# Start of the gated-linear-attention recurrence: order of the initial-state loads, the hand-over semaphores between the vector, scalar, tensor and sync engines, and small name clean-ups

A Trainium2 kernel in raw Bass, reviewed for correctness before it was run.

## The reference

~~~python
import jax, jax.numpy as jnp
from jax import lax
import numpy as np
D_MODEL = 1024
BATCH = 1
SEQ = 256
DEPTH = 1
DEC_BATCH = 1
DEC_SEQ = 2048
PAST_LEN = 512
GRID_W = 64
N_HEADS_GLA = 4
HEAD_DK = 128
HEAD_DV = 256
GLA_KDIM = N_HEADS_GLA * HEAD_DK
GLA_VDIM = N_HEADS_GLA * HEAD_DV
GATE_RANK = 16
GATE_NORM = 16.0
CHUNK = 64
N_FGROUPS = 4
FGROUP_CH = 128
FOURIER_DIM = N_FGROUPS * FGROUP_CH
ROPE_BASE = 10000.0
EPS = 1e-6
IN_DIM = 2 * GLA_KDIM + 2 * GLA_VDIM + 2 * GATE_RANK + 2 * FOURIER_DIM + 2 * D_MODEL
kernel_name = "hybrid_gla_fnet_diffusion_step"
def _rmsnorm(x, g):
    xf = x.astype(jnp.float32)
    xf = xf * lax.rsqrt(jnp.mean(xf * xf, axis=-1, keepdims=True) + EPS)
    return xf.astype(x.dtype) * g
def _grid_rope(n_tokens):
    rows = n_tokens // GRID_W
    r = jnp.repeat(jnp.arange(rows), GRID_W).astype(jnp.float32)
    col = jnp.tile(jnp.arange(GRID_W), rows).astype(jnp.float32)
    n_freq = HEAD_DK // 4
    freqs = ROPE_BASE ** (-jnp.arange(n_freq, dtype=jnp.float32) / n_freq)
    ang = jnp.concatenate([r[:, None] * freqs, col[:, None] * freqs], axis=-1)
    return jnp.cos(ang), jnp.sin(ang)
def _apply_rope(x, cos, sin):
    B, T, H, Dk = x.shape
    nf = Dk // 4
    xr = x.reshape(B, T, H, 2, 2, nf)
    x1, x2 = xr[..., 0, :], xr[..., 1, :]
    c = cos.reshape(T, 2, nf)[None, :, None].astype(x.dtype)
    s = sin.reshape(T, 2, nf)[None, :, None].astype(x.dtype)
    out = jnp.stack([x1 * c - x2 * s, x2 * c + x1 * s], axis=-2)
    return out.reshape(B, T, H, Dk)
def _gla_scan(q, k, v, g, s0):
    B, T, H, Dk = q.shape
    Dv = v.shape[-1]
    n = T // CHUNK
    f32 = jnp.float32
    qc = q.astype(f32).reshape(B, n, CHUNK, H, Dk)
    kc = k.astype(f32).reshape(B, n, CHUNK, H, Dk)
    vc = v.astype(f32).reshape(B, n, CHUNK, H, Dv)
    bc = jnp.cumsum(g.astype(f32).reshape(B, n, CHUNK, H, Dk), axis=2)
    b_last = bc[:, :, -1]
    q_dec = qc * jnp.exp(bc)
    k_inv = kc * jnp.exp(-bc)
    mask = jnp.tril(jnp.ones((CHUNK, CHUNK), dtype=bool))
    scores = jnp.where(mask, jnp.einsum('bnihd,bnjhd->bnhij', q_dec, k_inv), 0.0)
    o_intra = jnp.einsum('bnhij,bnjhe->bnihe', scores, vc)
    k_to_end = kc * jnp.exp(b_last[:, :, None] - bc)
    d_state = jnp.einsum('bnjhd,bnjhe->bnhde', k_to_end, vc)
    decay = jnp.exp(b_last)
    def step(s, inp):
        dec, ds = inp
        return dec[..., None] * s + ds, s
    s_final, s_prev = lax.scan(step, s0.astype(f32),
                               (jnp.moveaxis(decay, 1, 0), jnp.moveaxis(d_state, 1, 0)))
    s_prev = jnp.moveaxis(s_prev, 0, 1)
    o_inter = jnp.einsum('bnihd,bnhde->bnihe', q_dec, s_prev)
    o = (o_intra + o_inter).reshape(B, T, H, Dv)
    return o, s_final
def _layer(x, cond, s_f0, s_b0, rope, w_ada, b_ada, norm_g, w_in, w_af, b_af, w_ab, b_ab,
           gla_norm_g, w_four, w_proj_a, w_proj_b, w_out):
    B, T, _ = x.shape
    ada = jax.nn.silu(cond) @ w_ada + b_ada
    shift, scale, gate = jnp.split(ada, 3, axis=-1)
    h = _rmsnorm(x, norm_g) * (1 + scale[:, None]) + shift[:, None]
    z = h @ w_in
    sizes = (GLA_KDIM, GLA_KDIM, GLA_VDIM, GLA_VDIM, GATE_RANK, GATE_RANK,
             FOURIER_DIM, FOURIER_DIM, D_MODEL, D_MODEL)
    idx = [int(i) for i in np.cumsum(sizes)[:-1]]
    q, k, v, gate_a, r_f, r_b, u, gate_b, mg_a, mg_b = jnp.split(z, idx, axis=-1)
    q = q.reshape(B, T, N_HEADS_GLA, HEAD_DK)
    k = k.reshape(B, T, N_HEADS_GLA, HEAD_DK)
    v = v.reshape(B, T, N_HEADS_GLA, HEAD_DV)
    if rope is not None:
        q = _apply_rope(q, rope[0], rope[1])
        k = _apply_rope(k, rope[0], rope[1])
    q = q * (HEAD_DK ** -0.5)
    g_f = (jax.nn.log_sigmoid((r_f @ w_af + b_af).astype(jnp.float32)) / GATE_NORM).reshape(B, T, N_HEADS_GLA, HEAD_DK)
    g_b = (jax.nn.log_sigmoid((r_b @ w_ab + b_ab).astype(jnp.float32)) / GATE_NORM).reshape(B, T, N_HEADS_GLA, HEAD_DK)
    o_f, s_f = _gla_scan(q, k, v, g_f, s_f0)
    o_b, s_b = _gla_scan(q[:, ::-1], k[:, ::-1], v[:, ::-1], g_b[:, ::-1], s_b0)
    o = (o_f + o_b[:, ::-1]).astype(x.dtype)
    o = _rmsnorm(o, gla_norm_g).reshape(B, T, GLA_VDIM) * jax.nn.silu(gate_a)
    y_a = o @ w_proj_a
    uf = u.reshape(B, T, N_FGROUPS, FGROUP_CH).astype(jnp.float32)
    four = jnp.real(jnp.fft.fft2(uf, axes=(1, 3), norm="ortho")).astype(x.dtype)
    four = jnp.einsum('btgc,gcd->btgd', four, w_four).reshape(B, T, FOURIER_DIM) * jax.nn.silu(gate_b)
    y_b = four @ w_proj_b
    merged = jax.nn.sigmoid(mg_a) * y_a + jax.nn.sigmoid(mg_b) * y_b
    x = x + gate[:, None] * (merged @ w_out)
    return x, s_f, s_b
def setup_inputs(seed: int = 0) -> dict:
    key = jax.random.key(seed)
    ks = jax.random.split(key, 24)
    f32 = jnp.float32
    nrm = lambda k, shape, s: jax.random.normal(k, shape, f32) * s
    st_shape = (DEC_BATCH, DEPTH, N_HEADS_GLA, HEAD_DK, HEAD_DV)
    return {
        "x_prompt": nrm(ks[0], (BATCH, SEQ, D_MODEL), 1.0),
        "x_sample": nrm(ks[1], (DEC_BATCH, DEC_SEQ, D_MODEL), 1.0),
        "state_gla_fwd": nrm(ks[2], st_shape, 1.0),
        "state_gla_bwd": nrm(ks[3], st_shape, 1.0),
        "c": nrm(ks[4], (DEC_BATCH, D_MODEL), 1.0),
        "c_ctx": nrm(ks[5], (D_MODEL,), 1.0),
        "w_ada": nrm(ks[6], (DEPTH, D_MODEL, 3 * D_MODEL), 0.5 * D_MODEL ** -0.5),
        "b_ada": nrm(ks[7], (DEPTH, 3 * D_MODEL), 0.02),
        "norm_g": 1.0 + nrm(ks[8], (DEPTH, D_MODEL), 0.02),
        "w_in": nrm(ks[9], (DEPTH, D_MODEL, IN_DIM), D_MODEL ** -0.5),
        "w_alpha_fwd": nrm(ks[10], (DEPTH, GATE_RANK, GLA_KDIM), GATE_RANK ** -0.5),
        "b_alpha_fwd": nrm(ks[11], (DEPTH, GLA_KDIM), 0.02),
        "w_alpha_bwd": nrm(ks[12], (DEPTH, GATE_RANK, GLA_KDIM), GATE_RANK ** -0.5),
        "b_alpha_bwd": nrm(ks[13], (DEPTH, GLA_KDIM), 0.02),
        "gla_norm_g": 1.0 + nrm(ks[14], (DEPTH, HEAD_DV), 0.02),
        "w_four": nrm(ks[15], (DEPTH, N_FGROUPS, FGROUP_CH, FGROUP_CH), FGROUP_CH ** -0.5),
        "w_proj_a": nrm(ks[16], (DEPTH, GLA_VDIM, D_MODEL), GLA_VDIM ** -0.5),
        "w_proj_b": nrm(ks[17], (DEPTH, FOURIER_DIM, D_MODEL), FOURIER_DIM ** -0.5),
        "w_out": nrm(ks[18], (DEPTH, D_MODEL, D_MODEL), D_MODEL ** -0.5),
        "final_norm_g": 1.0 + nrm(ks[19], (D_MODEL,), 0.02),
    }
def reference(x_prompt, x_sample, state_gla_fwd, state_gla_bwd, c, c_ctx, w_ada, b_ada, norm_g,
              w_in, w_alpha_fwd, b_alpha_fwd, w_alpha_bwd, b_alpha_bwd, gla_norm_g, w_four,
              w_proj_a, w_proj_b, w_out, final_norm_g):
    b_p = x_prompt.shape[0]
    rope = _grid_rope(x_sample.shape[1])
    hp, hs = x_prompt, x_sample
    new_f, new_b = [], []
    for l in range(DEPTH):
        params = (w_ada[l], b_ada[l], norm_g[l], w_in[l], w_alpha_fwd[l], b_alpha_fwd[l],
                  w_alpha_bwd[l], b_alpha_bwd[l], gla_norm_g[l], w_four[l], w_proj_a[l],
                  w_proj_b[l], w_out[l])
        zeros = jnp.zeros((b_p, N_HEADS_GLA, HEAD_DK, HEAD_DV), jnp.float32)
        hp, sf, sb = _layer(hp, c_ctx[None, :], zeros, zeros, None, *params)
        new_f.append(sf.astype(x_prompt.dtype))
        new_b.append(sb.astype(x_prompt.dtype))
        hs, _, _ = _layer(hs, c, state_gla_fwd[:, l], state_gla_bwd[:, l], rope, *params)
    y_prompt = _rmsnorm(hp, final_norm_g)
    y_sample = _rmsnorm(hs, final_norm_g)
    new_state_fwd = jnp.stack(new_f, axis=1)
    new_state_bwd = jnp.stack(new_b, axis=1)
    return (y_prompt, y_sample, new_state_fwd, new_state_bwd)
_drawn_inputs = setup_inputs
def setup_inputs(seed=0):
    import zlib
    import numpy as np
    out = dict(_drawn_inputs(seed))
    spreads = {}
    factors = {'state_gla_fwd': 8.0,
     'state_gla_bwd': 8.0,
     'b_alpha_fwd': 5.591,
     'b_alpha_bwd': 5.597,
     'gla_norm_g': 8.0,
     'final_norm_g': 2.835}
    for name, (base, spread) in spreads.items():
        noise = np.random.default_rng([zlib.crc32(name.encode()), seed]).standard_normal(out[name].shape)
        drawn = base * np.exp(spread * noise) if base else spread * noise
        out[name] = __import__('jax').numpy.asarray(drawn.astype(out[name].dtype))
    for name, factor in factors.items():
        out[name] = (out[name] * factor).astype(out[name].dtype)
    return out
~~~

## The kernel before

This version passed the check below.

Parts that the change does not touch are left out, as marked.

~~~python
from contextlib import ExitStack
import numpy as np
import concourse.bass as bass
from concourse import mybir
F32 = mybir.dt.float32
F32R = mybir.dt.float32r
BF16 = mybir.dt.bfloat16
U32 = mybir.dt.uint32
ALU = mybir.AluOpType
ACT = mybir.ActivationFunctionType
P = 128
D = 1024
KT = D // P
LAT, CTX = 2048, 256
TOK = LAT + CTX
NT = TOK // P
LT = LAT // P
HEADS, DK, DV = 4, 128, 256
BLOCKS = [(0, 512), (512, 512), (1024, 512), (1536, 512), (2048, 256)]
NB = len(BLOCKS)
RANK = 16
GATE_NORM = 16.0
EPS = 1e-6
GROUPS = 4
N1 = 16
RB = 384
KA = KT + GROUPS
MB = 256
NM = TOK // MB
UNITS = 49
C_COND, C_NG, C_BADA, C_GG, C_BAF, C_BAB, C_ALL = 0, 16, 24, 48, 50, 54, 58
K_ID, K_UP, K_DW, K_ONE, K_ALL = 0, 128, 256, 384, 512
def build(nc, io, scratch):
    q_dram = scratch("qk_dram", [8, P, TOK])
    v_dram = scratch("v_dram", [4, P, NT, DV])
    e_dram = scratch("e_dram", [4, P, 2, 2, TOK])
    qk_dec = scratch("qk_dec", [8, P, 2, TOK])
    ga_dram = scratch("ga_dram", [8, P, TOK])
    u_dram = scratch("u_dram", [4, P, TOK])
    gb_dram = scratch("gb_dram", [4, P, TOK])
    mg_dram = scratch("mg_dram", [16, P, TOK])
    og_dram = scratch("og_dram", [8, P, TOK])
    gate_dram = scratch("gate_dram", [2, D])
    me_dram = scratch("me_dram", [8, P, TOK])
    ctx = ExitStack()
    with ctx:
        base = (nc.sbuf_base + 31) // 32 * 32
        end = nc.sbuf_usable_end
        class Region:
            def __init__(self, start):
                self.at = start
# ... lines 52 to 57 left out
        def sem(name):
            return ctx.enter_context(nc.semaphore(name))
        bank = [ctx.enter_context(nc.psum_tensor(f"bank{n}", [P, 512], F32)) for n in range(8)]
# ... lines 61 to 156 left out
        TERMS = [("b", c) for c in [*range(LT - 1, 0, -1), NT - 1, LT]] + [("f", c) for c in range(NT) if c != LT - 1]
        term = {t: j for j, t in enumerate(TERMS)}
        NTERM = len(TERMS)
        B_TERMS = LT + 1
# ... lines 161 to 261 left out
        A_QK = NB
        A_V = A_QK + 8 * NB
        A_GA = A_V + 4 * NT
        A_END = A_GA + 32 * NB
        SECTIONS = ((ga_dram, ACT.Silu, 0, 4), (u_dram, ACT.Copy, 8, 2), (gb_dram, ACT.Silu, 12, 2),
                    (mg_dram, ACT.Sigmoid, 16, 8))
        LOW_POOL = range(2, KA, 3)
        LOW_DVE = (2, 5)
# ... lines 270 to 272 left out
        R_BANK = (6, 7, 0, 1, 2)
# ... lines 274 to 279 left out
        Z_ORDER = [0, 1, 2, 3] + [4 * a + n for n in range(4) for a in (2, 3, 1)] + list(range(LT, NT))
# ... lines 281 to 309 left out
        def _(sp):
            sp.dma_start(consts[:, :], io["consts"]).then_inc(s_const, 16)
            at = 0
            for name, n in (("c", 8), ("c_ctx", 8), ("norm_g", 8), ("b_ada", 24), ("gla_norm_g", 2),
                            ("b_alpha_fwd", 4), ("b_alpha_bwd", 4)):
                sp.dma_start(h32[0][at:at + n, 0:P], io[name]).then_inc(s_rows, 16)
                at += n
            def x_block(b):
# ... lines 318 to 322 left out
            def ada_columns(n):
                sp.dma_start(wada[n % 2 if n < 4 else 0][:, :, :], io["w_ada"][n]).then_inc(s_wada[n % 2], 16)
            ada_columns(0)
            ada_columns(1)
# ... lines 327 to 335 left out
            ada_columns(5)
            sp.dma_start(w_raw[:, 1, :, :], io["w_in"][0]).then_inc(s_wraw[1], 16)
            for n in range(2):
                sp.wait_ge(s_gr, n + 1)
# ... lines 340 to 343 left out
            sp.wait_ge(s_grst, 32)
            sp.dma_start(w_raw[:, 0, :, :], io["w_in"][1]).then_inc(s_wraw[0], 16)
            sp.wait_ge(s_xt, KT * NB)
            sp.wait_ge(s_hhi, KT * NB)
# ... lines 348 to 354 left out
            for copy in range(3):
                p = 2 * RANK * copy
                sp.dma_start(walp_raw[p:p + RANK, 0:4, :], io["w_alpha_fwd"]).then_inc(s_wal, 16)
                sp.dma_start(walp_raw[p + RANK:p + 2 * RANK, 4:8, :], io["w_alpha_bwd"]).then_inc(s_wal, 16)
            def load_after(slot, n):
                sp.wait_ge(s_wlo, n + 1)
# ... lines 361 to 376 left out
            with sp.Fori(0, HEADS) as head:
                for u in range(2):
                    load_after(u, 9 + 2 * head + u)
                for g in range(NT // 3):
                    sp.wait_ge(s_ev, A_V + NT * head + 3 * g + 3)
                    sp.dma_start(v_dram[bass.ds(head, 1), :, 3 * g:3 * g + 3, :].rearrange("o p t c -> p (o t) c"),
                                 stage_v(g % 3)).then_inc(s_vst[g % 3], 16)
            sp.wait_ge(s_est, 16 * 8 * NB)
            for b in range(NB):
                sp.wait_ge(s_st[b], 16 * 8)
            R_STORE = {4: 0, 6: 1, 10: 2, 12: 3, 15: 4, 17: 5}
            R_LOAD = {0: 0, 1: 1, 5: 2, 7: 3, 11: 4, 13: 5}
            for dst, _, m0, pairs in SECTIONS:
                def rotate(i, at):
                    unit = m0 // 4 + i
                    sign = int(m0 >= 16)
                    if at in R_STORE:
                        x = R_STORE[at]
                        sp.wait_ge(s_rprod, 6 * unit + x + 1)
                        sp.dma_start(qk_dec[bass.ds(unit, 1), :, :, x * RB:(x + 1) * RB].rearrange("o p d n -> p (o d) n"),
                                     dec_in[:, x % 2, :, :]).then_inc(s_rst[x % 2], 16)
                    if at in R_LOAD:
                        x = R_LOAD[at]
                        slot, got, tok = x % 2, s_rld[x % 2], slice(x * RB, (x + 1) * RB)
                        src = q_dram[bass.ds(unit, 1), :, tok].rearrange("o p n -> p (o n)")
                        sp.wait_ge(s_rst[slot], 16 * (3 * unit + x // 2))
                        for h in range(2):
                            sp.dma_start(x_rot[64 * h:64 * h + 64, slot, 1, :], src[64 * (1 - h):64 * (1 - h) + 64, :]
                                         ).then_inc(got, 16)
                        sp.dma_start(x_rot[:, slot, 0, :], src).then_inc(got, 16)
                        sp.dma_start(dec_in[:, slot, :, :], e_dram[bass.ds(unit - 4 * sign, 1), :, sign, :, tok]
                                     .rearrange("o p d n -> p (o d) n")).then_inc(got, 16)
                        sp.dma_start(rope[:, slot, :, :], io["rope"][:, :, tok]).then_inc(got, 16)
                def store_four(i, final):
                    for u in range(4):
                        m = m0 + 4 * i + u
                        if not final or u < 2:
                            load_after(u % 2, 17 + m)
                        for b, (t0, n) in enumerate(BLOCKS):
                            sp.wait_ge(s_ev, A_GA + NB * m + b + 1)
                            sp.dma_start(dst[bass.ds(4 * i + u, 1), :, t0:t0 + n].rearrange("o p n -> p (o n)"),
                                         stage_b(b)).then_inc(s_st[b], 16)
                            rotate(i, NB * u + b)
                            if final and (u, b) == (3, 3):
                                for n in range(2):
                                    sp.wait_ge(s_rst[n], 16 * 24)
                                sp.dma_start(kk[0][:, 1, :], qk_dec[4, :, 1]).then_inc(s_kl[0], 16)
                final = dst is mg_dram
                with sp.Fori(0, pairs // 2 - final) as i:
                    store_four(i, False)
                if final:
                    store_four(pairs // 2 - 1, True)
            for b in range(NB):
                sp.wait_ge(s_st[b], 16 * 40)
            sp.wait_ge(s_mm, A_END)
            for g in range(3):
                sp.wait_ge(s_vst[g], 16 * 2 * HEADS)
            def load_head(head):
                n = head % 2
                if head:
                    sp.dma_start(kk[n][:, 1, :], qk_dec[4 + head, :, 1]).then_inc(s_kl[n], 16)
                for a, z in (((12, 16), (0, 12), (16, NT)) if n == 0 else ((0, NT),)):
                    sp.dma_start(v_ld[n][:, a:z, :], v_dram[head, :, a:z]).then_inc(s_v12 if a == 12 else s_vl[n], 16)
                    if head == 0 and a == 12:
                        for d, name in enumerate(("state_fwd", "state_bwd")):
                            sp.dma_start(s0[:, d, :, :], io[name].rearrange("h p c -> p h c")).then_inc(s_s0, 16)
                        sp.wait_ge(s_v12, 16)
                        sp.wait_ge(s_s0, 32)
                sp.dma_start(kk[n][:, 0, :], qk_dec[4 + head, :, 0]).then_inc(s_ql[n], 16)
                sp.dma_start(qd[n][:, :, :], qk_dec[head]).then_inc(s_ql[n], 16)
                sp.dma_start(ga_ld[n][:, :, :], ga_dram[2 * head:2 * head + 2].rearrange("e p n -> p e n")).then_inc(s_gl[n], 16)
            load_head(0)
            for head in range(HEADS):
                if head == HEADS - 1:
                    sp.wait_ge(s_gt, NT * head)
                    for g in range(GROUPS):
                        sp.dma_start(uf[:, g, :], u_dram[g]).then_inc(s_u, 16)
                    sp.dma_start(w4[:, :, :], io["w_four"]).then_inc(s_ctab, 16)
                    sp.dma_start(dft[:, :, :, :], io["dft"]).then_inc(s_ftab, 16)
                    sp.wait_ge(s_facn, 2)
                    sp.dma_start(chan[:, :, :], io["chan"]).then_inc(s_ctab, 16)
                if head + 1 < HEADS:
                    if head:
                        sp.wait_ge(s_gt, NT * head)
                    else:
                        sp.wait_ge(s_ql[0], 32)
                    load_head(head + 1)
                for b, (t0, n) in enumerate(BLOCKS):
                    sp.wait_ge(s_gt, NT * head + (t0 + n) // P)
                    sp.dma_start(og_dram[2 * head:2 * head + 2, :, t0:t0 + n].rearrange("e p n -> p e n"),
                                 og[:, b % 2, :, 0:n]).then_inc(s_ogst[b % 2], 16)
                sp.wait_ge(s_pu, NTERM * head + NTERM)
                sp.dma_start(io["new_fwd"][head], fin[:, head % 2, 0, :]).then_inc(s_fst, 16)
                sp.dma_start(io["new_bwd"][head], fin[:, head % 2, 1, :]).then_inc(s_fst, 16)
            sp.wait_ge(s_ogst[0], 16 * 3 * HEADS)
            sp.wait_ge(s_ogst[1], 16 * 2 * HEADS)
            sp.wait_ge(s_fst, 16 * 2 * HEADS)
            sp.dma_start(dft_c[:, :, :, :], io["dft_c"]).then_inc(s_ftab, 16)
            sp.wait_ge(s_zm, NT)
            for g in range(GROUPS):
                sp.dma_start(uf[:, g, :], gb_dram[g]).then_inc(s_gb, 16)
            def load_og(b, half):
                k = slice(4 * half, 4 * half + 4)
                t0 = b * MB if isinstance(b, int) else bass.ds(b * MB, MB)
                src = og_dram[k, :, b * MB:b * MB + MB] if isinstance(b, int) else og_dram[k, :, t0]
                sp.dma_start(og_ld[:, k, :], src.rearrange("k p n -> p k n")).then_inc(s_og[half], 16)
            def load_mg(b, j):
                rows = mg_dram[:, :, :].rearrange("(a j) p n -> j p a n", a=2)[j]
                src = rows[:, :, b * MB:b * MB + MB] if isinstance(b, int) else rows[:, :, bass.ds(b * MB, MB)]
                sp.dma_start(mg_ld[:, j % 4, :, :], src).then_inc(s_mg[j % 4], 16)
            for m in range(KA // 2):
                if m in (0, 2):
                    sp.wait_ge(s_l4, m // 2 + 1)
                if m >= 3:
                    done = [k for k in range(2 * m - 4)]
                    sp.wait_ge(s_pwl, sum(k not in LOW_POOL for k in done))
                    sp.wait_ge(s_pwp, sum(k in LOW_POOL for k in done))
                w, k = (io["w_proj_a"], 2 * m) if 2 * m < KT else (io["w_proj_b"], 2 * m - KT)
                sp.dma_start(pw_raw[:, 2 * m % 6:2 * m % 6 + 2, :], w[k:k + 2].rearrange("k p c -> p k c")
                             ).then_inc(s_pwr[m % 3], 16)
# ... lines 497 to 531 left out
            sp.wait_ge(s_y, 8 * NM)
            sp.dma_start(fng[:, :], io["final_norm_g"].to_broadcast([P, D])).then_inc(s_row3, 16)
            sp.dma_start(gate_b[:, :], io["b_gate"].to_broadcast([P, D])).then_inc(s_row3, 16)
            for r in range(2):
                sp.dma_start(res_gate[:, r, :], gate_dram[r:r + 1].to_broadcast([P, D])).then_inc(s_row3, 16)
            for j in range(4):
                sp.wait_ge(s_mest[j], 16 * 2 * NM)
            for u in range(2):
                sp.dma_start(x_in[:, u, :], io["x"][u * P:u * P + P, :]).then_inc(s_xin[u], 16)
            def out_block(b, final):
                if not final:
                    sp.wait_ge(s_ml, b + 1)
                    load_me(b + 1)
                for u in range(2):
                    if not final:
                        sp.wait_ge(s_add, 2 * b + u + 1)
                        sp.dma_start(x_in[:, u, :], io["x"][bass.ds((2 * b + u + 2) * P, P), :]).then_inc(s_xin[u], 16)
                for u in range(2):
                    sp.wait_ge(s_yn, 2 * b + u + 1)
# ... lines 551 to 622 left out
        def _(act):
# ... lines 624 to 703 left out
            act.activation(fac[:, :, :, :], tf[:, :, :, :], ACT.Exp, scale=1.0 / GATE_NORM).then_inc(s_fac, 1)
            act.activation(mid_e[:, :, :, :].rearrange("p d h c -> p (d h) c"), mid[:, :, :], ACT.Exp, scale=1.0 / GATE_NORM).then_inc(s_fac, 1)
            def act_head(head, n, i):
                def k_out(j):
# ... lines 708 to 710 left out
                def term_out(j):
# ... lines 712 to 714 left out
                    act.activation(ds_t[:, j % 2, :], bank[4 + j % 2][:, 0:DV], ACT.Copy,
                                   scale=fac_now[:, 0 if way == "f" else 1, n, c:c + 1]).then_inc(s_dt, 1)
                act.wait_ge(s_facn, i + 1)
                k_out(0)
                for j in range(B_TERMS):
# ... lines 720 to 770 left out
            def high_block(b, slot):
                if not isinstance(b, int):
                    act.wait_ge(s_y, 8 * (b - 1))
                for half in range(2):
                    k = slice(4 * half, 4 * half + 4)
                    high(s_og[half], in_hi[slot][:, k, :], og_ld[:, k, :], 16 * (b + 1), s_ih)
                act.activation(in_hi[slot][:, KT:KA, :], uf[:, :, bass.ds(b * MB, MB)], ACT.Copy).then_inc(s_ih, 1)
            act.wait_ge(s_fo, 17)
            high_block(0, 0)
# ... lines 780 to 811 left out
        def _(dve):
# ... lines 813 to 820 left out
            def normalise(b, s):
                x = x_tile(b, s)
                dve.tensor_scalar(x, x, rs0[:, s:s + 1], None, ALU.mult).then_inc(s_xn, 1)
            roots(0)
            for t in range(4):
# ... lines 826 to 899 left out
            for sec in range(2):
                with dve.Fori(0, 2) as i:
                    for u in range(2):
                        unit = 4 * sec + 2 * i + u
                        if u == 0:
                            dve.wait_ge(s_g, NB * unit)
                            dve.wait_ge(s_gabs, NB * unit)
                            dve.tensor_copy(walp_now[:, :, :], walp[:, bass.ds(unit, 2), :])
                            dve.tensor_copy(balp_now[:, :], cols[:, bass.ds(C_BAF + unit, 2)]).then_inc(s_now, 1)
                            dve.wait_ge(s_now, 2 * sec + i + 1)
                        dve.wait_ge(s_mm, A_QK + NB * unit)
                        split(1 - u, unit + 2, 2 * sec + i + 2)
                        for b, (t0, n) in enumerate(BLOCKS):
# ... lines 913 to 929 left out
                            mt, lt = (64, 0) if sec else (63, 127)
                            dve.tensor_copy(mid[:, bass.ds(unit, 1), t:t + chunks].rearrange("p o c -> p (o c)"), cc[:, :, mt])
                            dve.tensor_copy(last[:, bass.ds(unit, 1), t:t + chunks].rearrange("p o c -> p (o c)"), cc[:, :, lt])
                            dve.wait_ge(s_dec, 2 * e)
                            dve.tensor_tensor(bcs[:, 0:n].rearrange("p (c t) -> p c t", t=P), cc,
# ... lines 935 to 946 left out
            for _, _, m0, pairs in SECTIONS:
                def split_pair(i, final):
                    for u in range(2):
                        m = m0 + 2 * i + u
                        if final and u:
                            continue
                        dve.wait_ge(s_mm, A_GA + NB * m)
                        split(1 - u, 18 + m, 10 + m0 // 2 + i)
                final = m0 == 16
                with dve.Fori(0, pairs - final) as i:
                    split_pair(i, False)
                if final:
                    split_pair(pairs - 1, True)
            dve.wait_ge(s_mm, A_END)
            dve.wait_ge(s_ev, A_END)
            md = mid[:, :, :].rearrange("p (d h) c -> p d h c", d=2)
            dve.tensor_tensor(tf[:, :, :, :].rearrange("p d h c -> p (d h) c"), last[:, :, :], mid[:, :, :],
                              ALU.subtract).then_inc(s_tf, 1)
            dve.memset(pb[:, NT - 1, :], 0.0)
            dve.wait_ge(s_tf, 1)
            for n, (d, a, z) in enumerate(((0, 0, LT - 1), (0, LT, NT - 1), (1, 1, LT), (1, LT + 1, NT))):
                step = 1 if d == 0 else -1
                ins = dve.tensor_tensor(tf[:, d, :, a:z], tf[:, d, :, a:z], md[:, d, :, a + step:z + step], ALU.add)
            ins.then_inc(s_tf, 2)
            dve.wait_ge(s_fac, 2)
            dve.wait_ge(s_s0, 32)
            def dve_head(head, n):
                def update(j):
                    way, c = TERMS[j]
                    if way == "b":
                        old, d = state_b(n, c), 1
                        new = fin[:, n, 1, :] if c == LT else pb[:, c - 1, :]
                        if c == LT and n == 0:
                            dve.wait_ge(s_fst, fin_stored)
                        if 0 < c < LT:
                            dve.wait_ge(s_o, NT * head)
                    else:
                        old, d = state_f(n, c), 0
                        new = fin[:, n, 0, :] if c == NT - 1 else pf[:, (c + 1) % 2, :]
                        dve.wait_ge(s_o, NT * head + c)
                    dve.wait_ge(s_pu, NTERM * head + j)
                    dve.wait_ge(s_dt, NTERM * head + j + 1)
                    dve.scalar_tensor_tensor(new, old, fac_now[:, d, n, c:c + 1], ds_t[:, j % 2, :],
                                             ALU.mult, ALU.add).then_inc(s_pu, 1)
                def combine_backward(c):
                    dve.wait_ge(s_o, NT * head + max(c - 1, 0))
                    dve.wait_ge(s_sc, NT * head + c + 1)
# ... lines 994 to 1014 left out
                combine_forward(0)
                for c in range(NT):
                    if c + 1 < NT:
                        combine_backward(c + 1)
                        backward_in_place(c + 1)
                    if ("f", c) in term:
                        update(term["f", c])
                    else:
                        dve.memset(pad[:, :], 0.0)
                    if c + 1 < NT:
                        combine_forward(c + 1)
                    if c == 1:
                        dve.wait_ge(s_gl[n], gate_loads)
                    if c:
                        gate(c - 1)
                gate(NT - 1)
            with dve.Fori(0, HEADS // 2) as i:
                gate_loads, fin_stored = 16 * (i + 1), 64 * i
                dve.wait_ge(s_o, 2 * NT * i)
                dve.wait_ge(s_pu, 2 * NTERM * i)
                dve.tensor_copy(fac_now[:, :, :, :], fac[:, :, bass.ds(2 * i, 2), :])
                dve.tensor_copy(mid_now[:, :, :, :], mid_e[:, :, bass.ds(2 * i, 2), :])
                dve.tensor_copy(first[:, :, :, :].rearrange("p n d c -> p d n c"), s0[:, :, bass.ds(2 * i, 2), :]
                                ).then_inc(s_facn, 1)
                dve.wait_ge(s_facn, i + 1)
                for n in range(2):
                    for d, c in ((0, 0), (1, LT - 1)):
                        ins = dve.tensor_scalar(first[:, n, d, :], first[:, n, d, :], mid_now[:, d, n, c:c + 1], None, ALU.mult)
                ins.then_inc(s_p0, 1)
                dve.wait_ge(s_p0, i + 1)
                for n in range(2):
                    dve_head(2 * i + n, n)
            def twiddle(n):
                dve.wait_ge(s_tw, n)
                for c in range(1, 4):
                    sn = float(np.sin(2 * np.pi * n * c / N1))
                    z, o = zb[:, 4 * c + n, :, :], sb[:, 4 * c + n, :, :]
                    dve.scalar_tensor_tensor(o[:, 0, :], z[:, 1, :], sn, o[:, 0, :], ALU.mult, ALU.add)
                    ins = dve.scalar_tensor_tensor(o[:, 1, :], z[:, 0, :], -sn, o[:, 1, :], ALU.mult, ALU.add)
                ins.then_inc(s_twd, 1)
            def second(c):
                sums(dve, [sb[:, 4 * c + n, :, :] for n in range(4)], [zb[:, 4 * c + n, :, :] for n in range(4)]).then_inc(s_l3, 1)
                dve.wait_ge(s_l3, c + 1)
                turns(dve, [zb[:, 4 * c + n, :, :] for n in range(4)], [sb[:, 4 * c + d, :, :] for d in range(4)]).then_inc(s_l4, 1)
            def gate_latents(c):
                for d in range(4):
                    dve.wait_ge(s_f, 4 * c + d + 1)
                    y = uf[:, :, 0:LAT].rearrange("p g (k s) -> p g s k", s=N1)[:, :, c + 4 * d, :]
                    dve.tensor_tensor(y, bank[4 * (c % 2) + d][:, :].rearrange("p (g k) -> p g k", g=4), y, ALU.mult).then_inc(s_fo, 1)
            dve.wait_ge(s_z, 4)
            second(0)
# ... lines 1066 to 1090 left out
            def low_block(b, slot):
                for half in range(2):
                    k = slice(4 * half, 4 * half + 4)
                    low(in_lo[slot][:, k, :], og_ld[:, k, :], in_hi[slot][:, k, :], s_ih, 3 * b + half + 1, s_il)
                low(in_lo[slot][:, KT:KA, :], uf[:, :, bass.ds(b * MB, MB)], in_hi[slot][:, KT:KA, :], s_ih, 3 * b + 3, s_il)
            def gate_block(b):
                for j in range(8):
# ... lines 1098 to 1143 left out
        def _(pe):
# ... lines 1145 to 1206 left out
            for sec in range(2):
                with pe.Fori(0, 2) as i:
                    for u in range(2):
                        unit = 4 * sec + 2 * i + u
                        for b, (t0, n) in enumerate(BLOCKS):
                            e = NB * unit + b
                            def logits():
# ... lines 1214 to 1217 left out
                                pe.matmul(bank[5 + (NB * u + b) % 2][:, 0:n], walp_now[:, u, :], r_t[:, t0:t0 + n],
                                          start=True, stop=True).then_inc(s_g, 1)
                            if (sec, u, b) == (0, 0, 0):
                                pe.wait_ge(s_rlo, NB)
# ... lines 1222 to 1231 left out
            with pe.Fori(0, 2) as i:
                for pair in range(2):
                    head = 2 * i + pair
                    pe.wait_ge(s_wlo, 11 + 2 * head)
                    for t in range(NT):
                        pe.wait_ge(s_ev, A_V + NT * head + t - 2)
                        for k in range(KT):
                            for h, w in ((h_hi, w_hi), (h_hi, w_lo), (h_lo, w_hi)):
                                ins = pe.matmul(bank[5 + t % 3][:, 0:DV], h[:, k, t * P:t * P + P], w[pair][:, k, :],
                                                start=(k == 0 and h is h_hi and w is w_hi), stop=(k == KT - 1 and h is h_lo))
                        ins.then_inc(s_mm, 1)
            with pe.Fori(0, 16) as i:
# ... lines 1244 to 1250 left out
            def pe_head(head, n, i):
# ... lines 1252 to 1257 left out
                def state_term(j):
                    pe.wait_ge(s_dt, NTERM * head + max(j - 1, 0))
                    pe.wait_ge(s_kin, NTERM * head + j + 1)
                    pe.matmul(bank[4 + j % 2][:, 0:DV], kin[:, j % 2, :], v_ld[n][:, TERMS[j][1], :], start=True, stop=True
                              ).then_inc(s_ds, 1)
                def scores(c):
                    pe.wait_ge(s_cb, NT * head + max(c - 1, 0))
                    for d in range(2):
                        ins = pe.matmul(bank[c % 2][:, d * P:d * P + P], kk[n][:, d, c * P:c * P + P],
                                        qd[n][:, d, c * P:c * P + P], start=True, stop=True)
                    ins.then_inc(s_sc, 1)
                def output(c):
                    out = bank[2 + c % 2][:, 0:DV]
                    pe.wait_ge(s_on, NT * head + max(c - 1, 0))
                    pe.wait_ge(s_pu, NTERM * head + (term["f", c - 1] + 1 if ("f", c - 1) in term else
                                                     term["f", c - 2] + 1 if c else B_TERMS))
                    pe.wait_ge(s_cb, NT * head + c + 1)
                    pe.matmul(out, comb[:, c % 2, :], v_ld[n][:, c, :], start=True, stop=False)
                    pe.matmul(out, qd[n][:, 0, c * P:c * P + P], state_f(n, c), start=False, stop=False)
                    pe.matmul(out, qd[n][:, 1, c * P:c * P + P], state_b(n, c), start=False, stop=True).then_inc(s_o, 1)
                def turn_output(c):
                    pe.wait_ge(s_gt, NT * head + c)
                    pe.wait_ge(s_on, NT * head + c + 1)
                    for e in range(2):
                        ins = pe.transpose(bank[7][:, e * P:e * P + P], on[:, c % 2, e * P:e * P + P], ident)
                    ins.then_inc(s_ot, 1)
                pe.wait_ge(s_cb, NT * head)
                pe.wait_ge(s_kl[n], landed)
                turn(0)
                if n == 0:
                    pe.wait_ge(s_v12, landed)
                else:
                    pe.wait_ge(s_vl[n], landed)
                pe.wait_ge(s_p0, i + 1)
                for j in range(B_TERMS):
                    if j + 1 < B_TERMS:
                        turn(j + 1)
                    if j == 4 and n == 0:
                        pe.wait_ge(s_vl[0], 2 * landed)
                    state_term(j)
                pe.wait_ge(s_ql[n], 2 * landed)
                turn(term["f", 0])
                scores(0)
                for c in range(NT):
                    if ("f", c + 1) in term:
                        turn(term["f", c + 1])
                    if c + 1 < NT:
                        scores(c + 1)
                    if ("f", c) in term:
                        state_term(term["f", c])
                    output(c)
                    if c:
                        turn_output(c - 1)
                turn_output(NT - 1)
            with pe.Fori(0, HEADS // 2) as i:
                for n in range(2):
                    pe_head(2 * i + n, n, i)
            pe.wait_ge(s_cb, NT * HEADS)
            pe.wait_ge(s_on, NT * HEADS)
            pe.wait_ge(s_dt, NTERM * HEADS)
            pe.wait_ge(s_ctab, 32)
            for g in range(GROUPS):
                for r in range(2):
                    ins = pe.matmul(bank[g // 2][:, 256 * (g % 2) + P * r:256 * (g % 2) + P * r + P], chan[:, r, :], w4[:, g, :],
                                    start=True, stop=True)
                if g % 2:
                    ins.then_inc(s_cwm, 1)
            pe.wait_ge(s_u, 16 * GROUPS)
            pe.wait_ge(s_ub, 6)
            pe.wait_ge(s_cw, 2)
            for m, t in enumerate(Z_ORDER):
                if m >= 3:
                    pe.wait_ge(s_z, m - 2)
                for g in range(GROUPS):
                    ins = pe.matmul(bank[2 * (m % 3) + g // 2][:, 256 * (g % 2):256 * (g % 2) + 256], uf[:, g, t * P:t * P + P],
                                    cw[:, g, :, :].rearrange("p r c -> p (r c)"), start=True, stop=True)
                ins.then_inc(s_zm, 1)
            pe.wait_ge(s_gt, NT * HEADS)
# ... lines 1336 to 1343 left out
            for c in range(4):
# ... lines 1345 to 1350 left out
                for d in range(4):
# ... lines 1352 to 1355 left out
                    ins.then_inc(s_f, 1)
            def split_product(out, pairs, count, ready=None):
                for k, (st, mv) in enumerate(pairs):
                    if ready:
                        pe.wait_ge(ready, k + 1)
                    for p, (a, b) in enumerate(((0, 0), (0, 1), (1, 0))):
                        ins = pe.matmul(out, st[a], mv[b], start=(k == 0 and p == 0), stop=(k == count - 1 and p == 2))
                return ins
            pe.wait_ge(s_pwp, len(LOW_POOL))
            def branch_block(b, slot):
                pe.wait_ge(s_il, 3 * b + 3)
                for j in range(8):
                    pe.wait_ge(s_yg, 8 * b + j + 1)
                    for a, ks in enumerate((range(0, KT), range(KT, KA))):
                        ins = split_product(bank[j][:, a * MB:a * MB + MB],
                                            [((pw_hi[:, k, j * P:j * P + P], pw_lo[:, k, j * P:j * P + P]),
                                              (in_hi[slot][:, k, :], in_lo[slot][:, k, :])) for k in ks], len(ks))
                    ins.then_inc(s_y, 1)
            with pe.Fori(0, NM // 2) as i:
                for u in range(2):
                    branch_block(2 * i + u, u)
            branch_block(NM - 1, 0)
            pe.wait_ge(s_yg, 8 + 8 * NM)
            def out_tiles(b, slot, first=False):
                pe.wait_ge(s_ml, b + 1)
                for u in range(2):
                    pe.wait_ge(s_og3, 2 * b + u + 1)
                    for h in range(2):
                        ins = split_product(bank[4 * slot + 2 * u + h][:, :],
                                            [((me_hi[slot][:, k, u * P:u * P + P], me_lo[slot][:, k, u * P:u * P + P]),
                                              tuple(w_out_part(w, k)[:, 512 * h:512 * h + 512] for w in (ow_hi, ow_lo)))
                                             for k in range(KT)], KT, s_owl if first and u == h == 0 else None)
                    ins.then_inc(s_out, 1)
            out_tiles(0, 0, first=True)
            out_tiles(1, 1)
            with pe.Fori(1, NM // 2) as i:
                for u in range(2):
                    out_tiles(2 * i + u, u)
            out_tiles(NM - 1, 0)
    return nc
def constants():
    c = np.zeros((P, K_ALL), np.float32)
    c[:, K_ID:K_ID + P] = np.eye(P)
    c[:, K_UP:K_UP + P] = np.triu(np.ones((P, P)), 1)
    c[:, K_DW:K_DW + P] = 1 + np.eye(P)
    c[:, K_ONE:K_ONE + P] = 1
    return c
CHANNELS = np.arange(DK).reshape(2, 2, DK // 4).transpose(1, 0, 2).ravel()
def rope_tables():
    f = DK // 4
    freqs = np.float32(10000.0) ** (-np.arange(f, dtype=np.float32) / f)
    t = np.arange(LAT)
    out = np.zeros((P, 2, TOK), np.float32)
    out[:, 0, LAT:] = 1
    for a, at in enumerate((t // 64, t % 64)):
        ang = freqs[:, None] * at[None].astype(np.float32)
        for half in range(2):
            rows = slice(64 * half + 32 * a, 64 * half + 32 * a + 32)
# ... lines 1414 to 1416 left out
def fourier_tables():
    n = np.arange(P)
    ang = 2 * np.pi * np.outer(n, n) / P
    chan = np.stack([np.cos(ang), -np.sin(ang)], 1)
    k = N1 * n[None, :] + np.arange(N1)[:, None]
    ang = 2 * np.pi * (n[:, None, None] * k[None] % LAT) / LAT
    dft = np.stack([np.cos(ang), np.sin(ang)], 1) / np.sqrt(LAT * P)
    t = np.arange(CTX).reshape(CTX // P, P).T
    ang = 2 * np.pi * (t[:, :, None] * np.arange(CTX) % CTX) / CTX
    dft_c = np.stack([np.cos(ang), np.sin(ang)], 1) / np.sqrt(CTX * P)
    return {"chan": chan.astype(np.float32), "dft": dft.astype(np.float32), "dft_c": dft_c.astype(np.float32)}
def layout(a):
    w_in = a["w_in"][0]
    ranks = 2 * HEADS * DK + 2 * HEADS * DV
    order = np.concatenate([ranks + np.arange(P) % (2 * RANK), np.arange(ranks), np.arange(ranks + 2 * RANK, w_in.shape[1])])
    heads = (np.arange(2 * HEADS)[:, None] * DK + CHANNELS).ravel()
    order[P:P + 2 * HEADS * DK] = heads
    tiles = lambda w, c: w.reshape(w.shape[0] // P, P, -1, c).transpose(2, 1, 0, 3)
    return {
        "consts": constants(), "rope": rope_tables(), **fourier_tables(),
        "w_four": a["w_four"][0].transpose(1, 0, 2), "b_gate": a["b_ada"][:, 2 * D:], "final_norm_g": a["final_norm_g"][None],
        "w_proj_a": a["w_proj_a"][0].reshape(KT, P, D), "w_proj_b": a["w_proj_b"][0].reshape(GROUPS, P, D),
        "w_out": a["w_out"][0].reshape(KT, P, D),
        "state_fwd": a["state_gla_fwd"][0, 0][:, CHANNELS], "state_bwd": a["state_gla_bwd"][0, 0][:, CHANNELS],
        "x": np.concatenate([a["x_sample"][0], a["x_prompt"][0]]),
        "c": a["c"].reshape(8, P), "c_ctx": a["c_ctx"].reshape(8, P), "norm_g": a["norm_g"].reshape(8, P),
# ... lines 1443 to 1449 left out
OUTS = {"y": (TOK, D), "new_fwd": (HEADS, DK, DV), "new_bwd": (HEADS, DK, DV)}
def kernel(**inputs):
# ... lines 1452 to 1455 left out
    io = {k[3:]: nc.dram_tensor(k, v.shape, mybir.dt.from_np(v.dtype), kind="ExternalInput").ap() for k, v in arrays.items()}
    for k, shape in OUTS.items():
        io[k] = nc.dram_tensor(k, shape, F32, kind="ExternalOutput").ap()
    build(nc, io, lambda name, shape: nc.dram_tensor(name, shape, F32, kind="Internal").ap())
# ... lines 1460 to 1463 left out
~~~

## The change

The change lets the recurrence start its key transposes and state products before the initial states have arrived and been scaled. `s_facn` now announces only the decay tables `fac_now` and `mid_now`. `s_p0` counts two steps per pair of heads: the copy of the initial states into `first`, and their scaling. The tensor engine waits for the scaled states only before the output pass that reads them, and both state loads are issued ahead of the value loads. An unused constant is removed, and a parameter that shadowed the tensor `first` is renamed.

~~~diff
--- before.py
+++ after.py
@@ -26,9 +26,8 @@
 RB = 384
 KA = KT + GROUPS
 MB = 256
 NM = TOK // MB
-UNITS = 49
 C_COND, C_NG, C_BADA, C_GG, C_BAF, C_BAB, C_ALL = 0, 16, 24, 48, 50, 54, 58
 K_ID, K_UP, K_DW, K_ONE, K_ALL = 0, 128, 256, 384, 512
 def build(nc, io, scratch):
     q_dram = scratch("qk_dram", [8, P, TOK])
@@ -434,13 +433,14 @@
             def load_head(head):
                 n = head % 2
                 if head:
                     sp.dma_start(kk[n][:, 1, :], qk_dec[4 + head, :, 1]).then_inc(s_kl[n], 16)
+                if head == 0:
+                    for d, name in ((1, "state_bwd"), (0, "state_fwd")):
+                        sp.dma_start(s0[:, d, :, :], io[name].rearrange("h p c -> p h c")).then_inc(s_s0, 16)
                 for a, z in (((12, 16), (0, 12), (16, NT)) if n == 0 else ((0, NT),)):
                     sp.dma_start(v_ld[n][:, a:z, :], v_dram[head, :, a:z]).then_inc(s_v12 if a == 12 else s_vl[n], 16)
                     if head == 0 and a == 12:
-                        for d, name in enumerate(("state_fwd", "state_bwd")):
-                            sp.dma_start(s0[:, d, :, :], io[name].rearrange("h p c -> p h c")).then_inc(s_s0, 16)
                         sp.wait_ge(s_v12, 16)
                         sp.wait_ge(s_s0, 32)
                 sp.dma_start(kk[n][:, 0, :], qk_dec[4 + head, :, 0]).then_inc(s_ql[n], 16)
                 sp.dma_start(qd[n][:, :, :], qk_dec[head]).then_inc(s_ql[n], 16)
@@ -452,9 +452,9 @@
                     for g in range(GROUPS):
                         sp.dma_start(uf[:, g, :], u_dram[g]).then_inc(s_u, 16)
                     sp.dma_start(w4[:, :, :], io["w_four"]).then_inc(s_ctab, 16)
                     sp.dma_start(dft[:, :, :, :], io["dft"]).then_inc(s_ftab, 16)
-                    sp.wait_ge(s_facn, 2)
+                    sp.wait_ge(s_p0, 3)
                     sp.dma_start(chan[:, :, :], io["chan"]).then_inc(s_ctab, 16)
                 if head + 1 < HEADS:
                     if head:
                         sp.wait_ge(s_gt, NT * head)
@@ -968,9 +968,8 @@
                 step = 1 if d == 0 else -1
                 ins = dve.tensor_tensor(tf[:, d, :, a:z], tf[:, d, :, a:z], md[:, d, :, a + step:z + step], ALU.add)
             ins.then_inc(s_tf, 2)
             dve.wait_ge(s_fac, 2)
-            dve.wait_ge(s_s0, 32)
             def dve_head(head, n):
                 def update(j):
                     way, c = TERMS[j]
                     if way == "b":
@@ -1032,17 +1031,19 @@
                 gate_loads, fin_stored = 16 * (i + 1), 64 * i
                 dve.wait_ge(s_o, 2 * NT * i)
                 dve.wait_ge(s_pu, 2 * NTERM * i)
                 dve.tensor_copy(fac_now[:, :, :, :], fac[:, :, bass.ds(2 * i, 2), :])
-                dve.tensor_copy(mid_now[:, :, :, :], mid_e[:, :, bass.ds(2 * i, 2), :])
+                dve.tensor_copy(mid_now[:, :, :, :], mid_e[:, :, bass.ds(2 * i, 2), :]).then_inc(s_facn, 1)
+                dve.wait_ge(s_facn, i + 1)
+                dve.wait_ge(s_s0, 32)
                 dve.tensor_copy(first[:, :, :, :].rearrange("p n d c -> p d n c"), s0[:, :, bass.ds(2 * i, 2), :]
-                                ).then_inc(s_facn, 1)
-                dve.wait_ge(s_facn, i + 1)
+                                ).then_inc(s_p0, 1)
+                dve.wait_ge(s_p0, 2 * i + 1)
                 for n in range(2):
                     for d, c in ((0, 0), (1, LT - 1)):
                         ins = dve.tensor_scalar(first[:, n, d, :], first[:, n, d, :], mid_now[:, d, n, c:c + 1], None, ALU.mult)
                 ins.then_inc(s_p0, 1)
-                dve.wait_ge(s_p0, i + 1)
+                dve.wait_ge(s_p0, 2 * i + 2)
                 for n in range(2):
                     dve_head(2 * i + n, n)
             def twiddle(n):
                 dve.wait_ge(s_tw, n)
@@ -1287,16 +1288,16 @@
                 if n == 0:
                     pe.wait_ge(s_v12, landed)
                 else:
                     pe.wait_ge(s_vl[n], landed)
-                pe.wait_ge(s_p0, i + 1)
                 for j in range(B_TERMS):
                     if j + 1 < B_TERMS:
                         turn(j + 1)
                     if j == 4 and n == 0:
                         pe.wait_ge(s_vl[0], 2 * landed)
                     state_term(j)
                 pe.wait_ge(s_ql[n], 2 * landed)
+                pe.wait_ge(s_p0, 2 * i + 2)
                 turn(term["f", 0])
                 scores(0)
                 for c in range(NT):
                     if ("f", c + 1) in term:
@@ -1375,19 +1376,19 @@
                 for u in range(2):
                     branch_block(2 * i + u, u)
             branch_block(NM - 1, 0)
             pe.wait_ge(s_yg, 8 + 8 * NM)
-            def out_tiles(b, slot, first=False):
+            def out_tiles(b, slot, early=False):
                 pe.wait_ge(s_ml, b + 1)
                 for u in range(2):
                     pe.wait_ge(s_og3, 2 * b + u + 1)
                     for h in range(2):
                         ins = split_product(bank[4 * slot + 2 * u + h][:, :],
                                             [((me_hi[slot][:, k, u * P:u * P + P], me_lo[slot][:, k, u * P:u * P + P]),
                                               tuple(w_out_part(w, k)[:, 512 * h:512 * h + 512] for w in (ow_hi, ow_lo)))
-                                             for k in range(KT)], KT, s_owl if first and u == h == 0 else None)
+                                             for k in range(KT)], KT, s_owl if early and u == h == 0 else None)
                     ins.then_inc(s_out, 1)
-            out_tiles(0, 0, first=True)
+            out_tiles(0, 0, early=True)
             out_tiles(1, 1)
             with pe.Fori(1, NM // 2) as i:
                 for u in range(2):
                     out_tiles(2 * i + u, u)
~~~

## The check

The check is the build for the chip, then a run in the instruction-level simulator with its race detector on. The run must end, and the outputs must be finite and agree with the reference within bounds. The ways it can end:

A. it passes
B. a data race: two accesses to the same memory (SBUF, PSUM or DRAM) that nothing orders, a PSUM bank conflict among them
C. a semaphore race: a wait that different increments can meet, or an increment or clear that is not ordered with a wait and can change what the wait sees
D. deadlock or hang: instructions wait on each other for ever, whether the build finds the cycle, the simulator stops, or the run times out
E. NaN or inf turns up in an output or on the way
F. wrong values: finite, but they differ from the reference by more than the check allows
G. a read of memory that was never written or still holds another tile's data, or an access out of bounds
H. the build refuses the kernel: no space, an operand or instruction that the hardware rules do not allow, or a check of the builder such as low-precision accumulation
I. the chip stops the program with an error

## The review, before the run

**Counts of `s_p0`.** Trip 0 of the vector loop raises it to 1 with the copy into `first` and to 2 with the last scaling. Trip 1 raises it to 3 and 4. The vector engine waits at `2 * i + 1` and `2 * i + 2`, which gives 1, 2, 3, 4. The tensor engine waits at `2 * i + 2`, so 2 for heads 0 and 1 and 4 for heads 2 and 3. The sync engine's 3 is the second copy, the last read of `s0`. One engine makes every visible increment, in order, so no wait can be met by the wrong one.

**Counts of `s_facn`.** There is still one increment per trip, now on the `mid_now` copy. The `fac_now` copy comes just before it on the same in-order queue. The old code relied on the same ordering, with two copies ahead of the increment. The scalar engine's `act.wait_ge(s_facn, i + 1)` still covers the `fac_now` scales in `term_out`.

**Read-after-write on the vector engine.** The Trainium skill's VectorE page warns that a per-partition scalar can be read stale without a semaphore.
- `mid_now` is read after the wait on `s_facn`.
- `first` is scaled after `2 * i + 1`.
- `update` reads `first` after `2 * i + 2`.

All three are closed.

**Readers of `first`.** The tensor engine should read it only through `state_f` and `state_b`, which appear in `output`. `output` follows the moved wait. `state_term` reads `kin` and `v_ld`, guarded by `s_kin` and by `s_v12` or `s_vl`. Rewriting `first` on trip 1 follows `s_o >= 2 * NT` and `s_pu >= 2 * NTERM`.

**Banks 4 and 5.** The first `state_term` waits on `s_kin`. The scalar engine raises `s_kin` after `s_facn`, and `s_facn` follows the vector engine's `dve.wait_ge(s_ev, A_END)`. All projection evacuations are therefore over. Later heads are held by `s_dt >= NTERM * head`, with `NTERM` = 34.

**Loads of `s0`.** Index 1 still takes `state_bwd` and index 0 `state_fwd`. No wait stood between the old place and the new one, so the order against earlier users of that memory is unchanged. Both waits ask for the full 32 of two loads. `chan` follows `s_p0 >= 3`. The earlier `s_gt` wait already implies this, because head 2 must be finished.

**Deadlock.** The state loads depend on nothing from the recurrence. The sync engine's wait for them comes before the query loads and has no return edge. Backward terms need `s_pu`, which needs the scaled states, which need `s_s0` and, on trip 1, the `s_o` and `s_pu` counts of trip 0. No cycle appears.

**Names.** `UNITS` is used in no visible line. `early` replaces `first` at its definition, its use and its only keyword call.

**Least trusted place.** The old `dve.wait_ge(s_s0, 32)` stood before the `fac_now` and `mid_now` copies. It carried more than the states, because the sync engine issues those loads after `s_st[b] >= 16 * 40` and the `s_vst` waits. It therefore also ordered those copies, and the scalar engine's first `k_out`, after the last staging stores.

Now `fac_now`, `mid_now` and `kin[:, 0, :]` can be written while the final `stage_b` stores still read their source. `turn(0)` needs only `s_kl[0]`, and that load is issued at `(u, b) == (3, 3)`, before the last stores. `k_out(1)` and everything later is safe, since `turn(1)` follows `s_v12`.

This is a race only if one of those three small tiles shares bytes with a staging buffer, and the allocation lines are not shown. In the passing version `tf`, `fac`, `mid_e` and `pb[:, NT - 1, :]` were already written without that ordering. This suggests the small tables lie clear of the staging area. Hidden waits on `s_p0` with the old counts are a lesser worry.

**Numerics.** The arithmetic and its order are the same.

Chances: A 74%, B 14%, C 2%, D 3%, E 1%, F 2%, G 1%, H 3%, I 0%.

Forecast: A

## The result

The version passed the check.

## Which parts matter

Each of these was run through the same check:

- the change without its part at lines 438 to 442 (from `for a, z in (((12, 16), (0, 12), (16, NT)) if n == 0 else ((0, NT),)):`) of the kernel before: passed the check
- the change without its part at lines 456 to 972 (from `sp.wait_ge(s_facn, 2)`) of the kernel before: passed the check
- the change without its part at lines 1036 to 1044 (from `dve.tensor_copy(mid_now[:, :, :, :], mid_e[:, :, bass.ds(2 * i, 2), :]`) of the kernel before: read memory that it had not written, or went out of bounds ("RuntimeError: Attempt to read data for sbuf tensor s0_116 (id: 73) accessed memory that's potentially conflicting with /   - w_raw_79 (line 53, ")

## Why

**The read of `s0`.** This is the place the runs decide. The new `dve.wait_ge(s_s0, 32)` stands in the loop directly before the copy from `s0` to `first`, and 32 is the full count of the two state loads. With the part at lines 1036 to 1044 left out, that wait is gone, while the removal of the old one before the loop stays. The check then stopped on a read of `s0_116` in memory "potentially conflicting with" `w_raw_79`. So `s0` lies over bytes that `w_raw` used earlier, and nothing else makes the vector engine wait for the loads.

**The counts of `s_p0`.** Trip 0 raises it to 1 (copy) and 2 (scaling), and trip 1 to 3 and 4. The vector engine waits for 1, 2, 3, 4, the tensor engine for `2 * i + 2`, and the sync engine for 3. The run without the vector part also had the old count of one per trip. By the code, the tensor engine would then wait in trip 0 for a 2 that cannot come before trip 1. That hang was not seen, because the bad read came first.

**The moved tensor wait.** `state_term` reads `kin` and `v_ld`, each with its own wait. The scaled states are needed in `output`, through `state_f` and `state_b`, and the new `pe.wait_ge(s_p0, 2 * i + 2)` comes before the first `output`. A second line covers the same order. `output(0)` waits for `s_pu` at `NTERM * head + B_TERMS`, and `update` raises `s_pu` on the vector engine only after that engine's own wait for the scaling. A tensor count left at `i + 1` would therefore probably still be ordered by `s_pu` (not run).

**The scaling itself.** `mid_now` is a per-partition scalar. Its copy now raises `s_facn`, and the vector engine waits for `i + 1` before using it. `first` is scaled after `2 * i + 1`. Without the second wait, `first` would be read straight after its write with nothing ordering the two (not run). Without the first, the copy into `first` and the wait after it would still stand between the write of `mid_now` and its use.

**The early start of the scalar engine.** `act.wait_ge(s_facn, i + 1)` is now met before the state copy. The scalar engine needs `fac_now`, which is copied just before `mid_now` on the same queue. In trip 1, the rewrite of `fac_now` follows `s_pu` at `2 * NTERM * i`. Each `update` waits on `s_dt` first, so the scalar engine has then finished reading the old values.

**The `chan` load.** With the part at lines 456 to 972 left out, the sync engine waits for `s_facn` at 2, which now comes before trip 1's copy from `s0`. The old wait before the loop is also back. That version passed. The earlier `sp.wait_ge(s_gt, NT * head)` with head 3 asks for 54 tiles, which includes head 2, and head 2 runs in trip 1 after that copy. This fits the pass and makes `s_p0 >= 3` a second guard.

**The load order.** With the part at lines 438 to 442 left out, the state loads come after the first value load, as before, and the check passed. The choice between these two places did not decide whether the result is right.

**Not settled.** The removed outer wait also held `fac_now`, `mid_now` and the first `kin` write until after the last staging stores. The pass shows that the race detector found no conflict there. The allocation lines are left out, so whether separate memory or another wait is the reason stays open. No run measures the time gained.

## On a chip

`fac_now` is announced to the scalar engine by the increment on the next vector copy; the Trainium skill's VectorE page reports that one intervening vector operation removed stale same-engine reads, but it measures no ScalarE read of a vector write, so a chip run would have to confirm this hand-over. Nothing shown says whether the earlier start saves time on a chip.

## The review in hindsight

The forecast was right. One step that holds is the count: "Trip 0 of the vector loop raises it to 1 with the copy into `first` and to 2 with the last scaling", followed through every visible wait on the three engines. Its remark on `chan`, "The earlier `s_gt` wait already implies this", agrees with the run that put the old wait back and passed.

The place it trusted least, the ordering the removed outer wait gave against the staging stores, raised no conflict in the full version. The doubt was fair with the allocation out of view.

One flaw is real. The line the runs show to be decisive, the moved `dve.wait_ge(s_s0, 32)` before the copy from `s0`, was checked for its count in one sentence: "Both waits ask for the full 32 of two loads". That it was the only thing keeping the vector engine from reading `s0` too early was not spelled out. The deletion before the loop and the insertion inside it, read together, show that.

## What to carry to other kernels

When a wait moves later to let other work start, find every read and write that the old wait ordered, on every engine, and check that something still orders each of them. Here, leaving out the part with the new wait let a copy read a buffer whose bytes had belonged to an earlier tensor. When a semaphore changes from one increment per trip to two, recount every wait on it in every engine, trip by trip. A full DMA count such as 32 for two loads is the value to wait for, since the Trainium skill's DMA page says an intermediate value does not tell which bytes have landed.
